# Row-tiled pairing of attention score matmuls and HGRN chunk-state matmuls, with the attention PSUM job order rescheduled

A Trainium2 kernel in raw Bass, reviewed for correctness before it was run.

## The reference

~~~python
import jax, jax.numpy as jnp
from jax import lax
import numpy as np
D_MODEL = 1024
BATCH = 1
SEQ = 512
DEPTH = 1
D_MIX = D_MODEL
D_HGRN = D_MIX // 2
HGRN_HEAD_DIM = 128
HGRN_HEADS = D_HGRN // HGRN_HEAD_DIM
HGRN_CHUNK = 64
D_ATTN = D_MIX - D_HGRN
ATTN_HEAD_DIM = 64
ATTN_HEADS = D_ATTN // ATTN_HEAD_DIM
DILATED_PATTERNS = ((128, 1), (512, 4), (2048, 16))
D_IN_PROJ = 4 * D_HGRN + 3 * D_ATTN
N_EXPERTS = 32
TOP_K = 4
D_EXPERT = D_MODEL
SWIGLU_ALPHA = 1.702
SWIGLU_LIMIT = 7.0
MOE_BLOCK = 128
NORM_EPS = 1e-6
kernel_name = 'hymba_hgrn2_dilated_moe_block'
def _rmsnorm(x, g):
    xf = x.astype(jnp.float32)
    r = lax.rsqrt(jnp.mean(xf * xf, axis=-1, keepdims=True) + NORM_EPS)
    return (xf * r).astype(x.dtype) * g
def _head_rmsnorm(o, g, n_heads):
    B, S, W = o.shape
    of = o.astype(jnp.float32).reshape(B, S, n_heads, W // n_heads)
    of = of * lax.rsqrt(jnp.mean(of * of, axis=-1, keepdims=True) + NORM_EPS)
    return of.reshape(B, S, W).astype(o.dtype) * g
def _hgrn2(q, f_logit, v, lb):
    B, S, H, K = q.shape
    C = HGRN_CHUNK
    NC = S // C
    f = lb + (1.0 - lb) * jax.nn.sigmoid(f_logit)
    log_f = jnp.log(f)
    k = 1.0 - f
    def to_chunks(t):
        return t.reshape(B, NC, C, H, t.shape[-1]).transpose(1, 0, 3, 2, 4)
    causal = jnp.tril(jnp.ones((C, C), dtype=bool))
    def step(state, inp):
        qc, kc, vc, gc = inp
        b = jnp.cumsum(gc, axis=2)
        o_inter = jnp.einsum('bhtk,bhkv->bhtv', qc * jnp.exp(b), state)
        diff = b[:, :, :, None, :] - b[:, :, None, :, :]
        decay = jnp.exp(jnp.where(causal[:, :, None], diff, -jnp.inf))
        scores = jnp.einsum('bhtk,bhsk,bhtsk->bhts', qc, kc, decay)
        o_intra = jnp.einsum('bhts,bhsv->bhtv', scores, vc)
        b_last = b[:, :, -1:, :]
        new_state = (jnp.exp(b_last[:, :, 0, :])[..., None] * state
                     + jnp.einsum('bhsk,bhsv->bhkv', kc * jnp.exp(b_last - b), vc))
        return new_state, o_inter + o_intra
    V = v.shape[-1]
    s0 = jnp.zeros((B, H, K, V), jnp.float32)
    _, o = lax.scan(step, s0, (to_chunks(q), to_chunks(k), to_chunks(v), to_chunks(log_f)))
    return o.transpose(1, 0, 3, 2, 4).reshape(B, S, H * V)
def _dilated_pattern(q, k, v, window, dil):
    B, S, H, Dh = q.shape
    blk = window // dil
    span = dil * blk
    L = -(-S // span) * span
    M = L // dil
    nb = M // blk
    def to_classes(t):
        t = jnp.pad(t, ((0, 0), (0, L - S), (0, 0), (0, 0)))
        return t.reshape(B, M, dil, H, Dh).transpose(0, 2, 1, 3, 4).reshape(B, dil, nb, blk, H, Dh)
    def with_prev(t):
        prev = jnp.pad(t, ((0, 0), (0, 0), (1, 0), (0, 0), (0, 0), (0, 0)))[:, :, :-1]
        return jnp.concatenate([prev, t], axis=3)
    qc = to_classes(q)
    kw = with_prev(to_classes(k))
    vw = with_prev(to_classes(v))
    s = jnp.einsum('brnqhd,brnkhd->brnhqk', qc, kw) * (Dh ** -0.5)
    qi = jnp.arange(blk)[:, None]
    ki = jnp.arange(2 * blk)[None, :]
    dist = qi + blk - ki
    band = (dist >= 0) & (dist <= blk)
    has_prev = (jnp.arange(nb) > 0)[:, None, None] | (ki >= blk)[None]
    mask = band[None] & has_prev
    s = jnp.where(mask[None, None, :, None], s, -jnp.inf)
    m = jnp.max(s, axis=-1, keepdims=True)
    p = jnp.exp(s - m)
    den = jnp.sum(p, axis=-1)
    den_q = jnp.transpose(den, (0, 1, 2, 4, 3))
    o = jnp.einsum('brnhqk,brnkhd->brnqhd', p, vw) / den_q[..., None]
    lse = jnp.transpose(m[..., 0], (0, 1, 2, 4, 3)) + jnp.log(den_q)
    def from_classes(t):
        t = t.reshape((B, dil, M) + t.shape[4:])
        t = jnp.moveaxis(t, 1, 2)
        return t.reshape((B, L) + t.shape[3:])[:, :S]
    return from_classes(o), from_classes(lse)
def _dilated_mixture(q, k, v):
    outs = []
    lses = []
    for window, dil in DILATED_PATTERNS:
        o_p, lse_p = _dilated_pattern(q, k, v, window, dil)
        outs.append(o_p)
        lses.append(lse_p)
    wts = jax.nn.softmax(jnp.stack(lses, axis=0), axis=0)
    return jnp.sum(jnp.stack(outs, axis=0) * wts[..., None], axis=0)
def _clamped_swiglu(u):
    glu = jnp.minimum(u[..., ::2], SWIGLU_LIMIT)
    lin = jnp.clip(u[..., 1::2], -SWIGLU_LIMIT, SWIGLU_LIMIT)
    return glu * jax.nn.sigmoid(SWIGLU_ALPHA * glu) * (lin + 1.0)
def _moe(h, router_w, router_b, w_up, b_up, w_down, b_down):
    N, D = h.shape
    NK = N * TOP_K
    logits = (h @ router_w + router_b).astype(jnp.float32)
    top_vals, top_idx = lax.top_k(logits, TOP_K)
    gates = jax.nn.softmax(top_vals, axis=-1)
    flat_e = top_idx.reshape(-1)
    flat_tok = jnp.arange(NK, dtype=jnp.int32) // TOP_K
    order = jnp.argsort(flat_e)
    sorted_e = flat_e[order]
    sorted_tok = flat_tok[order]
    counts = jnp.bincount(flat_e, length=N_EXPERTS)
    padded = (counts + MOE_BLOCK - 1) // MOE_BLOCK * MOE_BLOCK
    pad_end = jnp.cumsum(padded)
    pad_start = pad_end - padded
    start = jnp.cumsum(counts) - counts
    dest = pad_start[sorted_e] + jnp.arange(NK, dtype=jnp.int32) - start[sorted_e]
    R = NK + N_EXPERTS * MOE_BLOCK
    NB = R // MOE_BLOCK
    xbuf = jnp.zeros((R, D), h.dtype).at[dest].set(h[sorted_tok])
    block_e = jnp.clip(jnp.searchsorted(pad_end, jnp.arange(NB) * MOE_BLOCK, side='right'),
                       0, N_EXPERTS - 1)
    def expert_block(args):
        xb, e = args
        u = xb @ w_up[e] + b_up[e]
        return _clamped_swiglu(u) @ w_down[e] + b_down[e]
    ybuf = lax.map(expert_block, (xbuf.reshape(NB, MOE_BLOCK, D), block_e)).reshape(R, D)
    y = ybuf[dest] * gates.reshape(-1)[order][:, None].astype(ybuf.dtype)
    return jnp.zeros((N, D), h.dtype).at[sorted_tok].add(y)
def setup_inputs(seed: int = 0) -> dict:
    key = jax.random.key(seed)
    ks = jax.random.split(key, 16)
    f32 = jnp.float32
    nrm = lambda k, shape, scale: jax.random.normal(k, shape, f32) * scale
    return {
        'x': jax.random.normal(ks[0], (BATCH, SEQ, D_MODEL), f32),
        'norm1_g': 1.0 + nrm(ks[1], (DEPTH, D_MODEL), 0.02),
        'w_in': nrm(ks[2], (DEPTH, D_MODEL, D_IN_PROJ), D_MODEL ** -0.5),
        'hgrn_lb_logits': nrm(ks[3], (DEPTH + 1, D_HGRN), 0.5),
        'hgrn_norm_g': 1.0 + nrm(ks[4], (DEPTH, D_HGRN), 0.02),
        'attn_norm_g': 1.0 + nrm(ks[5], (DEPTH, D_ATTN), 0.02),
        'w_out': nrm(ks[6], (DEPTH, D_MIX, D_MODEL), D_MIX ** -0.5),
        'norm2_g': 1.0 + nrm(ks[7], (DEPTH, D_MODEL), 0.02),
        'router_w': nrm(ks[8], (DEPTH, D_MODEL, N_EXPERTS), D_MODEL ** -0.5),
        'router_b': nrm(ks[9], (DEPTH, N_EXPERTS), 0.01),
        'w_up': nrm(ks[10], (DEPTH, N_EXPERTS, D_MODEL, 2 * D_EXPERT), D_MODEL ** -0.5),
        'b_up': nrm(ks[11], (DEPTH, N_EXPERTS, 2 * D_EXPERT), 0.01),
        'w_down': nrm(ks[12], (DEPTH, N_EXPERTS, D_EXPERT, D_MODEL), D_EXPERT ** -0.5),
        'b_down': nrm(ks[13], (DEPTH, N_EXPERTS, D_MODEL), 0.01),
        'final_norm_g': 1.0 + nrm(ks[14], (D_MODEL,), 0.02),
    }
def reference(x, norm1_g, w_in, hgrn_lb_logits, hgrn_norm_g, attn_norm_g, w_out, norm2_g,
              router_w, router_b, w_up, b_up, w_down, b_down, final_norm_g):
    B, S, D = x.shape
    f32 = jnp.float32
    lb_all = jnp.cumsum(jax.nn.softmax(hgrn_lb_logits.astype(f32), axis=0), axis=0)
    splits = [D_HGRN, 2 * D_HGRN, 3 * D_HGRN, 4 * D_HGRN, 4 * D_HGRN + D_ATTN, 4 * D_HGRN + 2 * D_ATTN]
    for l in range(DEPTH):
        h = _rmsnorm(x, norm1_g[l])
        proj = h @ w_in[l]
        hq, hf, hi, hg, aq, ak, av = jnp.split(proj, splits, axis=-1)
        lb = lb_all[l].reshape(HGRN_HEADS, HGRN_HEAD_DIM)
        to_h = lambda t: t.astype(f32).reshape(B, S, HGRN_HEADS, HGRN_HEAD_DIM)
        o_a = _hgrn2(to_h(hq), to_h(hf), to_h(hi), lb).astype(x.dtype)
        o_a = _head_rmsnorm(o_a, hgrn_norm_g[l], HGRN_HEADS) * jax.nn.silu(hg)
        to_a = lambda t: t.astype(f32).reshape(B, S, ATTN_HEADS, ATTN_HEAD_DIM)
        o_b = _dilated_mixture(to_a(aq), to_a(ak), to_a(av)).reshape(B, S, D_ATTN).astype(x.dtype)
        o_b = _head_rmsnorm(o_b, attn_norm_g[l], ATTN_HEADS)
        x = x + jnp.concatenate([o_a, o_b], axis=-1) @ w_out[l]
        h2 = _rmsnorm(x, norm2_g[l]).reshape(B * S, D)
        x = x + _moe(h2, router_w[l], router_b[l], w_up[l], b_up[l], w_down[l], b_down[l]).reshape(B, S, D)
    return _rmsnorm(x, final_norm_g)
_drawn_inputs = setup_inputs
def setup_inputs(seed=0):
    import zlib
    import numpy as np
    out = dict(_drawn_inputs(seed))
    spreads = {}
    factors = {'hgrn_norm_g': 3.163, 'b_up': 8.0, 'b_down': 8.0, 'final_norm_g': 2.872}
    for name, (base, spread) in spreads.items():
        noise = np.random.default_rng([zlib.crc32(name.encode()), seed]).standard_normal(out[name].shape)
        drawn = base * np.exp(spread * noise) if base else spread * noise
        out[name] = __import__('jax').numpy.asarray(drawn.astype(out[name].dtype))
    for name, factor in factors.items():
        out[name] = (out[name] * factor).astype(out[name].dtype)
    return out
~~~

## The kernel before

This version passed the check below.

Parts that the change does not touch are left out, as marked.

~~~python
import math
from contextlib import ExitStack
import numpy as np
import concourse.bass as bass
from concourse import mybir
F32 = mybir.dt.float32
F32R = mybir.dt.float32r
I32 = mybir.dt.int32
ALU = mybir.AluOpType
ACT = mybir.ActivationFunctionType
AX = mybir.AxisListType
P = 128
SEQ = 512
TT = SEQ // P
D = 1024
DK = D // P
HALF = D // 2
HH = 4
AH = 8
DH = HALF // AH
CH = 32
NCH = SEQ // CH
NE = 32
TOPK = 4
NF = 2 * D
EPS = 1e-6
ALPHA = 1.702
LIMIT = 7.0
SILU_LIMIT = ALPHA * LIMIT / (1.0 + math.exp(-ALPHA * LIMIT))
PATTERNS = ((128, 1), (512, 4), (2048, 16))
MAXX = 16
NEG = -1e30
RAW = 12
SPL = 6
UPC = DK
DNC = DK // 2
NC = UPC + DNC
PH = P // 2
PAIRS = (NE - 4) // 2
SMALLS = (NE - 2) // 2
def shape_constants():
# ... lines 42 to 49 left out
    for delta in range(TT - 1, -1, -1):
# ... lines 51 to 54 left out
        blocks.append(np.where(count > 0, np.log(np.maximum(count, 1)) * DH ** 0.5, NEG))
    cols["pairs"] = np.concatenate(blocks, 1)
    cols["chunk_causal"] = ((p // CH == f // CH) & (p <= f)) * 1.0
    cols["chunk_go"] = np.broadcast_to((np.arange(SEQ) % CH != 0)[None, :], (P, SEQ)) * 1.0
    cols["tile_go"] = np.broadcast_to((np.arange(TT * NE) % NE != 0)[None, :], (P, TT * NE)) * 1.0
    cols["free"] = np.concatenate([p >= 2, np.where(p < 2, p, 0)], 1) * 1.0
# ... lines 61 to 69 left out
def hybrid_moe_block(nc, x, norm1_g, w_in, lb_logits, hgrn_g, attn_g, w_out, norm2_g, router_w,
# ... lines 71 to 75 left out
    normed_dram = nc.dram_tensor("normed_rows", (SEQ + P, D), F32, kind="Internal").ap()
    acc_dram = nc.dram_tensor("residual_rows", (SEQ + P, D), F32, kind="Internal").ap()
    ctx = ExitStack()
    with ctx:
        sems = {}
        def S(name):
            if name not in sems:
                sems[name] = ctx.enter_context(nc.semaphore(name))
# ... lines 84 to 90 left out
        CW = max(b for _, b in where.values())
        C = at("shape_consts", [P, CW])
# ... lines 93 to 104 left out
        CNT = at("counts_i", [P, 2 * MAXX + 8], I32)
# ... lines 106 to 109 left out
        X = at("x_rows", [P, TT, D])
        ht0 = top[0]
        HT = at("h_T", [P, DK, SEQ])
# ... lines 113 to 115 left out
        F = at("f_T", [P, HH, SEQ])
        K = at("k_T", [P, HH, SEQ])
        Q = at("q_T", [P, HH, SEQ])
        g0 = top[0]
        G = at("gate_T", [P, HH, SEQ])
        v0 = top[0]
        V = at("v_rows", [P, TT, HALF])
        AQ = at("aq_T", [P, 4, SEQ])
        AK = at("ak_T", [P, 4, SEQ])
        AV = at("av_rows", [P, TT, HALF])
        oa0 = top[0]
        OA = at("attn_rows", [P, TT, HALF])
        rw_sb = at("router_w_sb", [P, DK, NE])
        hg0 = top[0]
        QE = at("q_mid", [P, 2, SEQ])
        KE = at("k_mid", [P, 2, SEQ])
        QB = at("q_start", [P, 2, SEQ])
        KD = at("k_end", [P, 2, SEQ])
        B = at("log_decay", [P, SEQ])
        DD = at("decay_to_mid", [P, SEQ])
        DE = at("decay_to_end", [P, SEQ])
        KDT = at("k_end_rows", [P, 2, TT, P])
        A = at("intra_T", [P, 2, TT, P])
        ST = at("states", [P, NCH, P])
        R = at("o_norm", [P, SEQ])
        RM = at("o_mean", [P, SEQ])
        RN = at("o_newton", [P, SEQ])
        SQ = at("o_sq", [P, SEQ])
        vec_rows = at("vec_rows", [24, P])
        HX = over("h_high", [P, DK, SEQ], ht0, F32R)
        HL = over("h_low", [P, DK, SEQ], shared, F32R)
        WPH = over("w_in_high", [P, 4, DK, P], wb0, F32R)
        WPL = over("w_in_low", [P, 4, DK, P], wb0 + 16384, F32R)
        WPR = over("w_in_raw", [P, 2, DK, P], oa0)
        XN = over("x_scaled", [P, TT, D], fk0)
        junk = over("x_sq", [P, D], g0)
        ZR = over("zero_rows", [P, D], hg0)
        E = over("scores", [P, 2, 1280], fk0)
        PTs = over("probs_T", [P, 2, 1280], fk0 + 10240)
        osq = over("attn_sq", [P, TT, DH], fk0 + 20480)
        assert fk0 + 20480 + 1024 <= g0
        H2T = HT[:, 0:HH, :].rearrange("p k s -> p (k s)").rearrange("p (b k m) -> p b k m", b=2, m=P)
# ... lines 158 to 160 left out
        LG = over("router_work", [P, 8, TT * NE], oa0)
        assert v0 + 20480 + 12288 <= oa0 and oa0 + 8192 <= hg0
        top[0] = hg0
        end = top[0] + 46 * 1024 + 512
        assert end <= nc.sbuf_usable_end, (end, nc.sbuf_usable_end)
        slot_at = [(hg0 if n < 6 else fk0 - 6 * 8192 if n < 9 else fk0 - RAW * 8192) + n * 8192 for n in range(RAW)]
        raw = [over(f"w_raw{n}", [P, NF], slot_at[n]) for n in range(RAW)]
        wl = [over(f"w_low{n}", [P, NF], slot_at[n], F32R) for n in range(RAW)]
# ... lines 169 to 172 left out
        XG = at("gathered", [P, D])
# ... lines 174 to 176 left out
        GL = at("glu", [P, D])
        LN = at("lin", [P, D])
        SG = at("sig", [P, D])
# ... lines 180 to 183 left out
        Y = at("y_rows", [P, D])
        BSU = at("bias_sel_up", [64, P], F32R)
        BSD = at("bias_sel_down", [64, P], F32R)
        BSU2 = at("bias_sel_up_half", [64, P], F32R)
        BSD2 = at("bias_sel_down_half", [64, P], F32R)
        ID = at("expert_ids", [P, NE + 1], I32)
        ES = at("bias_row_at", [64, NE + 1])
        small_row = at("small_row", [P, NE])
        IDXG = at("gather_rows", [P, 1], I32)
        IDXS = at("scatter_rows", [P, 1], I32)
        assert top[0] <= fk0 - 3 * 8192
        SEL = over("slot_sel", [P, TT, P], y0)
        FU = over("up_fold", [P, NF], gl0 + 4096, F32R)
        FY = over("down_fold", [P, D], y0, F32R)
        FM = over("fold", [P, P], fm0, F32R)
# ... lines 199 to 201 left out
        TA = over("turn_sel", [P, TOPK, TT, P], gl0 + 4096)
        TB = over("turn_vals", [P, TOPK, TT, NE, 2], gl0)
        TW = over("turn_work", [P, TOPK, TT, NE], al0)
        TP = over("turn_pos_work", [P, TOPK, TT, NE], al0 + 2048)
        XF = over("final_rows", [P, TT, D], shared)
        GF = over("final_g_rows", [P, D], shared + 16384)
        YF = over("final_out", [P, TT, D], shared + 16384 + 4096)
        PS = ctx.enter_context(nc.psum_tensor("psum", [P, 8, 512], F32))
# ... lines 210 to 217 left out
        ssa, ra = small[:, 96:128], small[:, 128:160]
        dec = small[:, 160:192]
        rtmp = small[:, 192:224]
        top8 = small[:, 224:256].rearrange("p (t n) -> p t n", n=8)
        rt = small[:, 256:264].rearrange("p (a t) -> p a t", t=TT)
        itf = small[:, 264:280]
        warm = small[:, 280:283]
        key_col, rank, is_small, place = (small[0:NE, 112 + n:113 + n] for n in range(4))
        key_row, diag, perm = LG[:, 6, 0:NE], LG[:, 6, NE:2 * NE], LG[:, 6, 2 * NE:3 * NE + 1]
        twice = LG[:, 1, 0:2 * NE]
        turn_pos = small[:, 96:112]
        counts = small[:, 288:320]
        jobs = [("vec",)] + [("hT", k) for k in range(DK)]
        for g in ("f", "q", "v"):
            jobs += [(g, j) for j in range(4)]
        BETWEEN = ("g", "aq", "ak", "av")
        for h in range(HH):
            g = BETWEEN[h]
            kv = [("kv", h, j) for j in range(4)]
            jobs += [("kdT", h), ("sc", h)] + ([(g, 0)] + kv if g != "av" else kv + [(g, 0)])
            jobs += [(g, 1), ("o", h), (g, 2), ("ss", h), (g, 3)]
        jobs += [("qk", 0, i) for i in range(TT)]
        for h in range(AH):
            if h + 1 < AH:
                jobs += [("qk", h + 1, i) for i in range(TT)]
            jobs += [("xa", n) for n in ([h - 1] if 1 <= h < AH - 1 else [])]
            jobs += [("pt", h, c) for c in range(3)] + [("pv", h)]
        LATE_SHARES = (2 * TT - 2, 2 * TT - 1)
        jobs += [("xa", n) for n in LATE_SHARES]
        jobs += [("oT", j) for j in range(4)]
        for i in range(TT + 2):
            jobs += [("x2", i, n) for n in range(2) if i < TT]
            jobs += [("h2T", i - 1, n) for n in range(2) if 1 <= i <= TT]
            jobs += [("lg", i - 2) for _ in range(1) if i >= 2]
        jobs += [("pos",)]
        number = {name: n for n, name in enumerate(jobs)}
        uses = [len([n for n in range(len(jobs)) if n % 8 == b]) for b in range(8)]
        bank_full = [S(f"bank_full{b}") for b in range(8)]
        bank_free = [S(f"bank_free{b}") for b in range(8)]
        def bank(*name):
            return PS[:, number[name] % 8, :]
        def full(eng, *name):
            n = number[name]
            eng.wait_ge(bank_full[n % 8], n // 8 + 1)
        def freed(eng, *name):
            n = number[name]
            eng.wait_ge(bank_free[n % 8], n // 8 + 1)
        def free_sem(*name):
            return bank_free[number[name] % 8]
        def full_sem(*name):
            return bank_full[number[name] % 8]
        GROUPS = {"f": 1, "g": 3, "q": 0, "v": 2, "aq": 4, "ak": 5, "av": 6}
        GORDER = ["f", "q", "v", "g", "aq", "ak", "av"]
        def used(eng, c):
            g = GORDER[c // 4]
            full(eng, g, 3 if g in ("v", "av") else c % 4)
        KB = {0: 0, 1: 512, 3: 896, 2: 1024}
        EOFF = [128 * i * (i + 1) // 2 for i in range(TT)]
        U = PS[:, 0:4, :]
        Yp = PS[:, 4:6, :]
        T = PS[:, 6:8, :].rearrange("p b (k m) -> p (b k) m", m=P)
# ... lines 279 to 292 left out
        class Chunks:
# ... lines 294 to 301 left out
            def starts(self, n):
                return self.off + n if self.mul == 0 else NC + n
        CHUNKS = [("up", c) for c in range(UPC)] + [("down", c) for c in range(DNC)]
        FIRST = Chunks(0, 0, 0)
        SECOND = Chunks(0, 0, UPC)
        END = Chunks(0, 0, UPC + NC * (NE - 1))
        THIRD = Chunks(0, 0, UPC + NC)
        LAST = Chunks(0, 0, UPC + NC * (NE - 2))
# ... lines 310 to 320 left out
        LAST_A = use_x(NE)
        OVER = LAST_A + 1
        block = ctx.enter_context(nc.Block())
        @block.sync
        def _(sp):
# ... lines 326 to 347 left out
            for n in range(2):
                sp.dma_start(Wb[:, n, :, :], w_out[:, n * 512:(n + 1) * 512].rearrange("(k p) n -> p k n", p=P)
                             ).then_inc(S(f"w_out{n}"), 16)
            sp.dma_start(X[:, :, :], xv).then_inc(S("x_again"), 16)
            def load(q, n, m, e):
                kind, c = CHUNKS[n]
                if q.starts(m) >= RAW:
                    sp.wait_ge(chunk_used, q.count(m, 1 - RAW))
                if kind == "up":
                    src = w_up[bass.ds(e, 1), c * P:(c + 1) * P, :].rearrange("e p n -> p (e n)")
                    dst = raw[q.slot(m, RAW)][:, :]
                else:
                    src = w_down[bass.ds(e, 1), 2 * c * P:2 * (c + 1) * P, :].rearrange("e (p t) n -> p (e t n)", t=2)
                    dst = raw[q.slot(m, RAW)][:, :]
                sp.dma_start(dst, src).then_inc(raw_landed[q.slot(m, RAW)], 16)
            def step(q, e_up, e_down, first=0):
                for n in range(first, NC):
                    e = e_up if n < UPC else e_down
                    if e is not None:
                        load(q, n, n if e_up is not None else n - UPC, e)
            freed(sp, "o", HH - 1)
            for n in range(6):
                load(FIRST, n, n, 0)
            sp.wait_ge(S("attn_read"), AH)
            sp.dma_start(G2[:, :], norm2_g.to_broadcast([P, D])).then_inc(S("g2_in"), 16)
            sp.dma_start(bias_raw[0:NE, 0:NF], b_up).then_inc(S("bias_in"), 16)
# ... lines 374 to 473 left out
        def hgrn_exps(act, h):
# ... lines 475 to 483 left out
            act.activation(QB[:, b, :], B[:, :], ACT.Exp).then_inc(S("exps"), 1)
            act.activation(dec[:, NCH * b:NCH * (b + 1)], B[:, CH - 1::CH], ACT.Exp).then_inc(S("exps"), 1)
        @block.scalar
        def _(act):
# ... lines 488 to 723 left out
        def _(dve):
# ... lines 725 to 781 left out
            def chunked(ap):
                return ap.rearrange("p (c s) -> p c s", s=CH)
            def decays(h):
                if h == 0:
                    dve.wait_ge(S("log_f"), HH)
                else:
                    dve.wait_ge(S("exps"), 5 * h)
                link(dve.tensor_tensor_scan(B[:, :], cst("chunk_go"), F[:, h, :], 0.0, ALU.mult, ALU.add))
                bc = chunked(B[:, :])
                mid = bc[:, :, CH // 2 - 1:CH // 2].broadcast_to([P, NCH, CH])
                end = bc[:, :, CH - 1:CH].broadcast_to([P, NCH, CH])
                dve.tensor_tensor(chunked(DE[:, :]), end, bc, ALU.subtract).then_inc(S("decays"), 1)
                dve.tensor_tensor(chunked(DD[:, :]), bc, mid, ALU.subtract).then_inc(S("decays"), 1)
# ... lines 795 to 807 left out
            for h in range(HH):
# ... lines 809 to 817 left out
                for j in range(4):
                    full(dve, "kv", h, j)
                if h:
                    full(dve, "o", h - 1)
                for c in range(1, NCH):
                    kv = bank("kv", h, (c - 1) % 4)[:, (c - 1) // 4 * P:(c - 1) // 4 * P + P]
                    if c == 1:
                        ins = dve.tensor_copy(ST[:, 1, :], kv)
                    else:
                        ins = dve.scalar_tensor_tensor(ST[:, c, :], ST[:, c - 1, :],
                                                       dec[:, NCH * b + c - 1:NCH * b + c], kv, ALU.mult, ALU.add)
                    if c >= NCH - 4:
                        last = {NCH - 4: 3, NCH - 3: 0, NCH - 2: 1, NCH - 1: 2}[c]
                        ins.then_inc(free_sem("kv", h, last), 1)
                        if c < NCH - 1:
                            freed(dve, "kv", h, last)
                    else:
                        link(ins)
                if h + 1 < HH:
# ... lines 837 to 852 left out
                if h == 0:
                    gate(3)
                else:
                    freed(dve, "g", h)
                if h + 1 < HH:
                    w_low(19 + 4 * h)
            def masked_max(h):
                for i in range(TT):
                    full(dve, "qk", h, i)
                    n = TT * (h % 2) + i
                    if h >= 2:
                        full(dve, "pt", h - 2, 2)
                    dve.tensor_tensor_reduce(E[:, h % 2, EOFF[i]:EOFF[i] + P * (i + 1)], bank("qk", h, i)[:, 0:P * (i + 1)],
                                             cst("pairs")[:, (TT - 1 - i) * P:], 1.0, -3e38, ALU.add, ALU.max,
                                             mx[:, n:n + 1]).then_inc(free_sem("qk", h, i), 1)
                    freed(dve, "qk", h, i)
                    dve.tensor_scalar(nmx[:, n:n + 1], mx[:, n:n + 1], -DH ** -0.5, None, ALU.mult
                                      ).then_inc(S("neg_max"), 1)
            def add_share(*name):
                i, n = (name[1] // 2, name[1] % 2) if name[0] == "xa" else name[1:]
                full(dve, *name)
                dve.tensor_tensor(X[:, i, n * 512:(n + 1) * 512], X[:, i, n * 512:(n + 1) * 512], bank(*name), ALU.add
                                  ).then_inc(free_sem(*name), 1)
            masked_max(0)
            for h in range(AH):
                if h + 1 < AH:
                    masked_max(h + 1)
                if 1 <= h < AH - 1:
                    if h == 1:
                        dve.wait_ge(S("x_again"), 16)
                    add_share("xa", h - 1)
                full(dve, "pt", h, 1)
                if h >= 2:
                    full(dve, "pv", h - 2)
                dve.tensor_copy(PTs[:, h % 2, 512:1024], bank("pt", h, 1)).then_inc(free_sem("pt", h, 1), 1)
                dve.wait_ge(S("probs"), TT * (h + 1))
                b = TT * (h % 2)
                link(dve.reciprocal(rden[:, b:b + TT], den[:, b:b + TT]))
                full(dve, "pv", h)
                dve.tensor_tensor(OA[:, :, h * DH:(h + 1) * DH], bank("pv", h)[:, 0:TT * DH].rearrange("p (t d) -> p t d", d=DH),
                                  spread(rden[:, b:b + TT], DH), ALU.mult).then_inc(free_sem("pv", h), 1)
                freed(dve, "pv", h)
                oh = OA[:, :, h * DH:(h + 1) * DH]
                link(dve.tensor_tensor(osq[:, :, :], oh, oh, ALU.mult))
                link(dve.tensor_reduce(ssa[:, TT * h:TT * (h + 1)], osq[:, :, :], AX.X, ALU.add))
            mean_eps(ssa, ssa, DH)
            link(refined(ra, ssa, rtmp[:, 0:AH * TT]))
            for h in range(AH):
                oh = OA[:, :, h * DH:(h + 1) * DH]
                dve.tensor_tensor(oh, oh, spread(ra[:, TT * h:TT * (h + 1)], DH), ALU.mult).then_inc(S("attn_read"), 1)
            dve.wait_ge(S("bias_in"), 64)
            dve.tensor_copy(bias_hl[:, :], bias_raw[:, :]).then_inc(S("bias_high"), 1)
            dve.wait_ge(S("bias_high"), 1)
            link(dve.tensor_tensor(bias_hl[NE:2 * NE, :], bias_raw[NE:2 * NE, :], bias_hl[NE:2 * NE, :].bitcast(F32), ALU.subtract))
            for n in LATE_SHARES:
                add_share("xa", n)
            dve.wait_ge(S("g2_in"), 16)
            for i in range(TT + 2):
                if i < TT:
                    for n in range(2):
                        freed(dve, "xa", 2 * i + n)
                        add_share("x2", i, n)
                    dve.wait_ge(S("ss2"), i + 1)
                    r, mean = r2[:, i:i + 1], ss2[:, i:i + 1]
                    mean_eps(mean, mean, D)
                    link(refined(r, mean, rtmp[:, 0:1]))
                    dve.scalar_tensor_tensor(H2[:, i, :], X[:, i, :], r, G2[:, :], ALU.mult, ALU.mult
# ... lines 920 to 926 left out
                if i >= 2:
                    full(dve, "lg", i - 2)
                    tile = slice((i - 2) * NE, (i - 1) * NE)
                    dve.tensor_copy(LG[:, 0, tile], bank("lg", i - 2)[:, 0:NE]).then_inc(free_sem("lg", i - 2), 1)
                    freed(dve, "lg", i - 2)
# ... lines 932 to 1017 left out
            def make_sel(col, offset=None):
                for i in range(TT):
                    p_col = pos_t[:, i, bass.ds(col, 1)]
                    if offset is None:
                        ins = dve.tensor_scalar(SEL[:, i, :], cst("iota"), p_col, None, ALU.is_equal)
                    else:
                        ins = dve.tensor_scalar(SEL[:, i, :], cst("iota"), p_col, offset, ALU.subtract, ALU.is_equal)
                    ins.then_inc(sel_ready, 1)
# ... lines 1026 to 1160 left out
        def _(pe):
            def begin(*name):
                n = number[name]
                if n >= 8:
                    pe.wait_ge(bank_free[n % 8], n // 8)
                return bank(*name)
            def blocks_of(o):
                return o.rearrange("p (t m) -> p t m", m=P)
            def blocks(*name):
                return blocks_of(begin(*name))
            pe.wait_ge(S("c_in"), 16)
            pe.wait_ge(S("vec_in"), 64)
            pe.transpose(begin("vec")[:, 0:24], vec_rows[:, :], ident[0:24, 0:24]).then_inc(full_sem("vec"), 1)
            for k in range(DK):
                o = blocks("hT", k)
                for i in range(TT):
                    if i < TT // 2:
                        pe.wait_ge(S("xn"), i + 1)
                    else:
                        pe.wait_ge(S("xn_rest"), i + 1 - TT // 2)
                    ins = pe.transpose(o[:, i, :], XN[:, i, k * P:(k + 1) * P], ident)
                ins.then_inc(full_sem("hT", k), 1)
            def project(g, j):
                c = 4 * GORDER.index(g) + j
                rows = g in ("v", "av")
                pe.wait_ge(S("w_in_low"), c - j + 4 if rows else c + 1)
                o = begin(g, j)
                for k in range(DK):
                    if c == 0:
                        freed(pe, "hT", k)
                    for h_part, w_part in ((HL, WPH), (HX, WPH), (HX, WPL)):
                        if rows:
                            ins = pe.matmul(blocks_of(o), h_part[:, k, j * P:(j + 1) * P], w_part[:, :, k, :],
                                            start=(k == 0 and h_part is HL), stop=(k == DK - 1 and w_part is WPL))
                        else:
                            ins = pe.matmul(o, w_part[:, j, k, :], h_part[:, k, :],
                                            start=(k == 0 and h_part is HL), stop=(k == DK - 1 and w_part is WPL))
                ins.then_inc(full_sem(g, j), 1)
            for g in ("f", "q", "v"):
                for j in range(4):
                    project(g, j)
            def hgrn_inputs(h):
                b = h % 2
                pe.wait_ge(S("qk_scaled"), 4 * (h + 1))
                o = blocks("kdT", h)
                for i in range(TT):
                    ins = pe.transpose(o[:, i, :], KD[:, b, i * P:(i + 1) * P], ident)
                ins.then_inc(full_sem("kdT", h), 1)
                o = blocks("sc", h)
                for i in range(TT):
                    s = slice(i * P, (i + 1) * P)
                    ins = pe.matmul(o[:, i, :], KE[:, b, s], QE[:, b, s], start=True, stop=True)
                ins.then_inc(full_sem("sc", h), 1)
                if BETWEEN[h] != "av":
                    project(BETWEEN[h], 0)
                freed(pe, "kdT", h)
                if h == 0:
                    for j in range(4):
                        freed(pe, "v", j)
                for j in range(4):
                    o = blocks("kv", h, j)
                    r = slice(j * CH, (j + 1) * CH)
                    for i in range(TT):
                        ins = pe.matmul(o[:, i, :], KDT[r, b, i, :], V[r, i, h * P:(h + 1) * P], start=True, stop=True)
                    ins.then_inc(full_sem("kv", h, j), 1)
                if BETWEEN[h] == "av":
                    project(BETWEEN[h], 0)
                project(BETWEEN[h], 1)
            def hgrn_outputs(h):
                b = h % 2
                o = begin("o", h)
                freed(pe, "sc", h)
                freed(pe, "kv", h, 2)
                for i in range(TT):
                    s = slice(i * P, (i + 1) * P)
                    ins = pe.matmul(o[:, s], V[:, i, h * P:(h + 1) * P], A[:, b, i, :], start=(i == 0), stop=False,
                                    skip_group_check=True)
                for c in range(1, NCH):
                    s = slice(c * CH, (c + 1) * CH)
                    ins = pe.matmul(o[:, s], ST[:, c, :], QB[:, b, s], start=False, stop=(c == NCH - 1),
                                    skip_group_check=True)
                ins.then_inc(full_sem("o", h), 1)
                project(BETWEEN[h], 2)
                o = begin("ss", h)
                pe.wait_ge(S("o_sq"), h + 1)
                pe.matmul(o, ones, SQ[:, :], start=True, stop=True).then_inc(full_sem("ss", h), 1)
                project(BETWEEN[h], 3)
            for h in range(HH):
                hgrn_inputs(h)
                hgrn_outputs(h)
            def attn_scores(h):
                if h == 0:
                    for j in range(4):
                        freed(pe, "aq", j)
                        freed(pe, "ak", j)
                        freed(pe, "av", j)
                r = slice(DH * (h % 2), DH * (h % 2) + DH)
                for i in range(TT):
                    ins = pe.matmul(begin("qk", h, i)[:, 0:(i + 1) * P], AQ[r, h // 2, i * P:(i + 1) * P],
                                    AK[r, h // 2, 0:(i + 1) * P], start=True, stop=True)
                    ins.then_inc(full_sem("qk", h, i), 1)
            def hgrn_share(n):
                if n == 0:
                    for h in range(HH):
                        freed(pe, "o", h)
                    pe.wait_ge(S("w_out0"), 16)
                    pe.wait_ge(S("w_out1"), 16)
                i = n // 2
                o = begin("xa", n)
                for k in range(HH):
                    ins = pe.matmul(o, G[:, k, i * P:(i + 1) * P], Wb[:, n % 2, k, :], start=(k == 0), stop=(k == HH - 1))
                ins.then_inc(full_sem("xa", n), 1)
            attn_scores(0)
            for h in range(AH):
                if h + 1 < AH:
                    attn_scores(h + 1)
                if 1 <= h < AH - 1:
                    hgrn_share(h - 1)
                pe.wait_ge(S("probs"), TT * (h + 1))
                for c, tiles in enumerate(((0,), (1, 3), (2,))):
                    o = begin("pt", h, c)
                    for kt in tiles:
                        for i in range(kt, TT):
                            a = KB[kt] - KB[tiles[0]] + (i - kt) * P
                            e0 = EOFF[i] + kt * P
                            ins = pe.transpose(o[:, a:a + P], E[:, h % 2, e0:e0 + P], ident)
                    ins.then_inc(full_sem("pt", h, c), 1)
                o = begin("pv", h)
                for c in range(3):
                    freed(pe, "pt", h, c)
                for i in range(TT):
                    for kt in range(i + 1):
                        a = KB[kt] + (i - kt) * P
                        ins = pe.matmul(o[:, i * DH:(i + 1) * DH], PTs[:, h % 2, a:a + P], AV[:, kt, h * DH:(h + 1) * DH],
                                        start=(kt == 0), stop=(kt == i))
                ins.then_inc(full_sem("pv", h), 1)
            for n in LATE_SHARES:
                hgrn_share(n)
            pe.wait_ge(S("attn_read"), AH)
            for j in range(4):
                o = blocks("oT", j)
                for i in range(TT):
                    ins = pe.transpose(o[:, i, :], OA[:, i, j * P:(j + 1) * P], ident)
                ins.then_inc(full_sem("oT", j), 1)
            for j in range(4):
                freed(pe, "oT", j)
            pe.wait_ge(S("rw_in"), 16)
            pe.wait_ge(S("rb_in"), 16)
            for i in range(TT + 2):
                for n in range(2):
                    if i < TT:
                        o = begin("x2", i, n)
                        for k in range(HH, DK):
                            ins = pe.matmul(o, HT[:, k, i * P:(i + 1) * P], Wb[:, n, k, :], start=(k == HH), stop=(k == DK - 1))
                        ins.then_inc(full_sem("x2", i, n), 1)
                for n in range(2):
                    if 1 <= i <= TT:
                        pe.wait_ge(S("h2_rows"), i)
                        o = blocks("h2T", i - 1, n)
                        for k in range(4):
                            c = (4 * n + k) * P
                            ins = pe.transpose(o[:, k, :], H2[:, i - 1, c:c + P], ident)
                        ins.then_inc(full_sem("h2T", i - 1, n), 1)
                if i >= 2:
                    o = begin("lg", i - 2)[:, 0:NE]
                    for n in range(2):
                        freed(pe, "h2T", i - 2, n)
                    for k in range(DK):
                        pe.matmul(o, H2T[:, (i - 2) % 2, k, :], rw_sb[:, k, :], start=(k == 0), stop=False)
                    ins = pe.matmul(o, ones[0:1, :], rb_row[0:1, :], start=False, stop=True)
                    ins.then_inc(full_sem("lg", i - 2), 1)
            pe.wait_ge(S("selected"), 1)
            o = begin("pos")
            sel = LG[:, 2, :].rearrange("p (t e) -> p t e", e=NE)
            counts_of = o[:, 0:(TT + 1) * NE].rearrange("p (t e) -> p t e", e=NE)
            pe.matmul(o[:, 0:(TT + 1) * NE], cst("before"), LG[:, 2:4, :].rearrange("p n e -> p (n e)")[:, 0:(TT + 1) * NE],
                      start=True, stop=False, skip_group_check=True)
            for t in range(TT):
                ins = pe.matmul(counts_of[:, t + 1:, :], ones, sel[:, t:t + 1, :].broadcast_to([P, TT - t, NE]), start=False,
                                stop=(t == TT - 1), skip_group_check=True)
            ins.then_inc(full_sem("pos"), 1)
            def select(n, use, col):
                pe.wait_ge(sel_ready, n * TT + TT)
# ... lines 1344 to 1356 left out
            def order():
                pe.wait_ge(order_ready, 1)
                pe.matmul(Yflat[:, 0:NE], cst("tok")[0:NE, 0:1].broadcast_to([NE, P]), perm[0:NE, 0:NE], start=True, stop=True)
                pe.matmul(Yflat[0:64, 64:64 + NE + 1], twice[0:NE, :], perm[0:NE, :], start=True, stop=True)
                pe.matmul(Yflat[:, 128:128 + NE], ones[0:NE, :], diag[0:NE, :], start=True, stop=True).then_inc(S("order_full"), 1)
            def x_transposed(g, use, rows=P):
                pe.wait_ge(gathered, (g + 1) * 16)
# ... lines 1364 to 1378 left out
            def products(o, passes, width, first=False, last=False):
                for n, (x_part, w_part) in enumerate(passes):
                    for j in range(width // 512):
                        ins = pe.matmul(o[:, j, :], x_part, w_part[:, j * 512:(j + 1) * 512], start=(first and n == 0),
                                        stop=(last and n == len(passes) - 1))
                return ins
            def passes(high, low, w_high, w_low):
# ... lines 1386 to 1388 left out
            def up(p, sel=None):
# ... lines 1390 to 1393 left out
                for j in range(4):
                    pe.matmul(U[:, j, :], (BSU if sel is None else sel)[:, :], bias_hl[:, j * 512:(j + 1) * 512], start=True, stop=False)
            def up_chunk(q, c):
                pe.wait_ge(wl_ready, q.count(c, 1))
# ... lines 1398 to 1403 left out
            def up_fold(fold):
                pe.wait_ge(u_half, fold + 1)
                for j in range(4):
                    ins = pe.matmul(U[:, j, :], FM[PH:P, :], FU[PH:P, j * 512:(j + 1) * 512], start=False, stop=True, skip_group_check=True)
                ins.then_inc(u_folded, 1)
            def down(p, a_use):
# ... lines 1410 to 1412 left out
            def down_chunk(q, m, c):
                pe.wait_ge(wl_ready, q.count(m, 1))
                s = q.slot(m, SPL)
                for t in range(2):
                    k, w = 2 * c + t, slice(t * D, (t + 1) * D)
                    ins = products(Yp, passes(ah[:, k, :], al[:, k, :], wh[:, s, w], wl[q.slot(m, RAW)][:, w]), D, first=(k == 0))
                ins.then_inc(chunk_used, 1)
            def down_bias(p):
                pe.wait_ge(bsd_ready, p + 1)
                for j in range(2):
                    ins = pe.matmul(Yp[:, j, :], BSD[:, :], bias_hl[:, NF + j * 512:NF + (j + 1) * 512], start=False, stop=True)
                ins.then_inc(y_full, 1)
            def down_bias_half(p):
                pe.wait_ge(bsd_ready, p + 1)
                for j in range(2):
                    pe.matmul(Yp[:, j, :], BSD2[:, :], bias_hl[:, NF + j * 512:NF + (j + 1) * 512], start=True, stop=False)
            def down_chunk_half(q, m, c):
                pe.wait_ge(wl_ready, q.count(m, 1))
                s = q.slot(m, SPL)
                for t in range(2):
                    k, w = 2 * c + t, slice(t * D, (t + 1) * D)
                    ins = products(Yp, half_passes(ah[:, k, :], wh[:, s, w], wl[q.slot(m, RAW)][:, w]), D, last=(k == DK - 1))
                ins.then_inc(chunk_used, 1)
            def down_fold(fold):
                pe.wait_ge(y_half, fold + 1)
                for j in range(2):
                    ins = pe.matmul(Yp[:, j, :], FM[PH:P, :], FY[PH:P, j * 512:(j + 1) * 512], start=False, stop=True, skip_group_check=True)
                ins.then_inc(y_full, 1)
            def big_step(p, q, half_before, more=True):
                up(p)
                for c in range(UPC):
                    up_chunk(q, c)
                    if c == 1:
                        a_transposed(p - 1, use_a(p - 1), PH if half_before else P)
                down(p - 1, use_a(p - 1))
                if half_before:
                    down_bias_half(p - 1)
                for c in range(DNC):
                    if half_before:
                        down_chunk_half(q, UPC + c, c)
                    else:
                        down_chunk(q, UPC + c, c)
                    if c == 0 and more:
                        x_transposed(p + 1, use_x(p + 1), PH)
                if not half_before:
# ... lines 1458 to 1516 left out
def kernel(**inputs):
# ... lines 1518 to 1525 left out
    args = [nc.dram_tensor(name, a.shape, mybir.dt.from_np(a.dtype), kind="ExternalInput").ap() for name, a in arrays.items()]
    out = nc.dram_tensor("out", (1, SEQ, D), F32, kind="ExternalOutput").ap()
# ... lines 1528 to 1531 left out
~~~

## The change

The change places matmuls that use different row groups of the PE array next to each other so that they can overlap. The two 64-row heads of an attention pair now alternate score matmuls, and the four 32-row chunk products `kv` are interleaved by tile. The job list that hands out the eight PSUM banks is rewritten so that a whole pair of heads is scored at once, two heads ahead of use. The row-max work and the `xa` output-projection shares on the Vector engine move to match.

~~~diff
--- before.py
+++ after.py
@@ -235,14 +235,18 @@
             g = BETWEEN[h]
             kv = [("kv", h, j) for j in range(4)]
             jobs += [("kdT", h), ("sc", h)] + ([(g, 0)] + kv if g != "av" else kv + [(g, 0)])
             jobs += [(g, 1), ("o", h), (g, 2), ("ss", h), (g, 3)]
-        jobs += [("qk", 0, i) for i in range(TT)]
+        def pair_scores(h):
+            return [("qk", g, i) for g in (h, h + 1) for i in range(TT)]
+        jobs += pair_scores(0)
+        SHARES = {1: 0, 2: 1, 3: 2, 4: 3, 5: 4, 6: 5}
         for h in range(AH):
-            if h + 1 < AH:
-                jobs += [("qk", h + 1, i) for i in range(TT)]
-            jobs += [("xa", n) for n in ([h - 1] if 1 <= h < AH - 1 else [])]
             jobs += [("pt", h, c) for c in range(3)] + [("pv", h)]
+            if h % 2 == 0 and h + 2 < AH:
+                jobs += pair_scores(h + 2)
+            if h in SHARES:
+                jobs += [("xa", SHARES[h])]
         LATE_SHARES = (2 * TT - 2, 2 * TT - 1)
         jobs += [("xa", n) for n in LATE_SHARES]
         jobs += [("oT", j) for j in range(4)]
         for i in range(TT + 2):
@@ -873,15 +877,10 @@
                 full(dve, *name)
                 dve.tensor_tensor(X[:, i, n * 512:(n + 1) * 512], X[:, i, n * 512:(n + 1) * 512], bank(*name), ALU.add
                                   ).then_inc(free_sem(*name), 1)
             masked_max(0)
+            masked_max(1)
             for h in range(AH):
-                if h + 1 < AH:
-                    masked_max(h + 1)
-                if 1 <= h < AH - 1:
-                    if h == 1:
-                        dve.wait_ge(S("x_again"), 16)
-                    add_share("xa", h - 1)
                 full(dve, "pt", h, 1)
                 if h >= 2:
                     full(dve, "pv", h - 2)
                 dve.tensor_copy(PTs[:, h % 2, 512:1024], bank("pt", h, 1)).then_inc(free_sem("pt", h, 1), 1)
@@ -890,12 +889,18 @@
                 link(dve.reciprocal(rden[:, b:b + TT], den[:, b:b + TT]))
                 full(dve, "pv", h)
                 dve.tensor_tensor(OA[:, :, h * DH:(h + 1) * DH], bank("pv", h)[:, 0:TT * DH].rearrange("p (t d) -> p t d", d=DH),
                                   spread(rden[:, b:b + TT], DH), ALU.mult).then_inc(free_sem("pv", h), 1)
+                if h + 2 < AH:
+                    masked_max(h + 2)
                 freed(dve, "pv", h)
                 oh = OA[:, :, h * DH:(h + 1) * DH]
                 link(dve.tensor_tensor(osq[:, :, :], oh, oh, ALU.mult))
                 link(dve.tensor_reduce(ssa[:, TT * h:TT * (h + 1)], osq[:, :, :], AX.X, ALU.add))
+                if h in SHARES:
+                    if SHARES[h] == 0:
+                        dve.wait_ge(S("x_again"), 16)
+                    add_share("xa", SHARES[h])
             mean_eps(ssa, ssa, DH)
             link(refined(ra, ssa, rtmp[:, 0:AH * TT]))
             for h in range(AH):
                 oh = OA[:, :, h * DH:(h + 1) * DH]
@@ -1216,14 +1221,15 @@
                 freed(pe, "kdT", h)
                 if h == 0:
                     for j in range(4):
                         freed(pe, "v", j)
-                for j in range(4):
-                    o = blocks("kv", h, j)
-                    r = slice(j * CH, (j + 1) * CH)
-                    for i in range(TT):
-                        ins = pe.matmul(o[:, i, :], KDT[r, b, i, :], V[r, i, h * P:(h + 1) * P], start=True, stop=True)
-                    ins.then_inc(full_sem("kv", h, j), 1)
+                kv = [blocks("kv", h, j) for j in range(4)]
+                for i in range(TT):
+                    for j in range(4):
+                        r = slice(j * CH, (j + 1) * CH)
+                        ins = pe.matmul(kv[j][:, i, :], KDT[r, b, i, :], V[r, i, h * P:(h + 1) * P], start=True, stop=True)
+                        if i == TT - 1:
+                            ins.then_inc(full_sem("kv", h, j), 1)
                 if BETWEEN[h] == "av":
                     project(BETWEEN[h], 0)
                 project(BETWEEN[h], 1)
             def hgrn_outputs(h):
@@ -1253,13 +1259,13 @@
                     for j in range(4):
                         freed(pe, "aq", j)
                         freed(pe, "ak", j)
                         freed(pe, "av", j)
-                r = slice(DH * (h % 2), DH * (h % 2) + DH)
                 for i in range(TT):
-                    ins = pe.matmul(begin("qk", h, i)[:, 0:(i + 1) * P], AQ[r, h // 2, i * P:(i + 1) * P],
-                                    AK[r, h // 2, 0:(i + 1) * P], start=True, stop=True)
-                    ins.then_inc(full_sem("qk", h, i), 1)
+                    for g in (h, h + 1):
+                        r = slice(DH * (g % 2), DH * (g % 2) + DH)
+                        pe.matmul(begin("qk", g, i)[:, 0:(i + 1) * P], AQ[r, h // 2, i * P:(i + 1) * P],
+                                  AK[r, h // 2, 0:(i + 1) * P], start=True, stop=True).then_inc(full_sem("qk", g, i), 1)
             def hgrn_share(n):
                 if n == 0:
                     for h in range(HH):
                         freed(pe, "o", h)
@@ -1271,12 +1277,8 @@
                     ins = pe.matmul(o, G[:, k, i * P:(i + 1) * P], Wb[:, n % 2, k, :], start=(k == 0), stop=(k == HH - 1))
                 ins.then_inc(full_sem("xa", n), 1)
             attn_scores(0)
             for h in range(AH):
-                if h + 1 < AH:
-                    attn_scores(h + 1)
-                if 1 <= h < AH - 1:
-                    hgrn_share(h - 1)
                 pe.wait_ge(S("probs"), TT * (h + 1))
                 for c, tiles in enumerate(((0,), (1, 3), (2,))):
                     o = begin("pt", h, c)
                     for kt in tiles:
@@ -1293,8 +1295,12 @@
                         a = KB[kt] + (i - kt) * P
                         ins = pe.matmul(o[:, i * DH:(i + 1) * DH], PTs[:, h % 2, a:a + P], AV[:, kt, h * DH:(h + 1) * DH],
                                         start=(kt == 0), stop=(kt == i))
                 ins.then_inc(full_sem("pv", h), 1)
+                if h % 2 == 0 and h + 2 < AH:
+                    attn_scores(h + 2)
+                if h in SHARES:
+                    hgrn_share(SHARES[h])
             for n in LATE_SHARES:
                 hgrn_share(n)
             pe.wait_ge(S("attn_read"), AH)
             for j in range(4):
~~~

## The check

The check is the build for the chip, then a run in the instruction-level simulator with its race detector on. The run must end, and the outputs must be finite and agree with the reference within bounds. The ways it can end:

A. it passes
B. a data race: two accesses to the same memory (SBUF, PSUM or DRAM) that nothing orders, a PSUM bank conflict among them
C. a semaphore race: a wait that different increments can meet, or an increment or clear that is not ordered with a wait and can change what the wait sees
D. deadlock or hang: instructions wait on each other for ever, whether the build finds the cycle, the simulator stops, or the run times out
E. NaN or inf turns up in an output or on the way
F. wrong values: finite, but they differ from the reference by more than the check allows
G. a read of memory that was never written or still holds another tile's data, or an access out of bounds
H. the build refuses the kernel: no space, an operand or instruction that the hardware rules do not allow, or a check of the builder such as low-precision accumulation
I. the chip stops the program with an error

## The review, before the run

**Interleaved `kv` matmuls.** Each `j` keeps its own bank, since the four jobs have consecutive numbers. Row tiles that run side by side therefore never write one bank, which the Trainium skill's page "PSUM — Partial Sum Buffer" requires. Each full increment sits on that bank's last matmul (`i == TT - 1`). All four `begin` waits now come first, but DVE already waited for all four banks before using any, so no new dependency appears. Safe.

**SBUF reuse in attention.**
- `E[:, h % 2]` is rewritten by `masked_max(h + 2)` only after `full(dve, "pt", h-2, 2)` inside that function, which follows the last transpose of the old probabilities. Safe.
- `nmx` is covered by the same wait, because PE passes `probs` before those transposes. Safe.
- `den` is read by the linked reciprocal before the later `masked_max` raises `neg_max`. Safe.
- `PTs` keeps its `full(dve, "pv", h - 2)` wait on the DVE copy. Safe.
- The `x_again` wait still precedes the first `add_share`. Safe.

**Semaphore order per bank.** PE issues the pair out of job order, but the eight jobs of a pair occupy eight different banks. Each bank's increments therefore stay in order.

**Bank numbering.** This is the doubtful place. `vec`, `hT`, and f/q/v take jobs 0–20, and the four HGRN heads take 12 each, so attention starts at job 69:

| Jobs | Numbers |
|---|---|
| qk0, qk1 | 69–76 |
| pt0, pv0 | 77–79, 80 |
| qk2, qk3 | 81–84, 85–88 |
| pt1, pv1, xa0 | 89–91, 92, 93 |
| pt2, pv2 | 94–96, 97 |
| qk4, qk5 | 98–101, 102–105 |
| xa1 | 106 |
| pt3, pv3, xa2 | 107–109, 110, 111 |

A pair holds all eight banks. Until DVE runs the odd head's `masked_max`, only the even head's four banks come back. The odd head's `masked_max` runs one DVE iteration later, after that iteration's `full(dve, "pv", h)`. So at most four jobs may stand between the pair and that point: three `pt` and one `pv`.

For h=1 this fits. pt1 and pv1 (89–92) reuse the banks of qk2 (81–84), which `masked_max(2)` frees in DVE iteration 0.

For h=3 it does not. The share `xa1` follows the pair and takes the first qk4 bank: 106 reuses 98. Then pt3 reuses 99–101, and pv3 (110) falls on bank 6, whose previous user is 102, `("qk", 5, 0)`. `begin("pv", 3)` waits for `bank_free[6] >= 13`. The thirteenth increment comes from `masked_max(5)`, the only place that frees `qk`.

DVE calls `masked_max(5)` in iteration h=3, below `full(dve, "pv", h)` and the `OA` multiply. It is stuck on `full(dve, "pv", 3)`, which needs PE's pv3 matmuls. PE waits for DVE to free qk5's first bank, and DVE waits for PE to fill pv3. No other engine can supply either increment, so the cycle is certain.

The same pattern recurs at h=5: `xa3` is 124, pv5 is 128, and bank 0 belongs to 120, `("qk", 7, 0)`.

The old order avoided this because `masked_max(h + 1)` came before the `pt` and `pv` waits of head h. Placing the even-head share before `pair_scores(h + 2)` in the job list and on PE would give pv3 the last qk4 bank. DVE would then also need `add_share` ahead of `masked_max(h + 2)`. Running the odd head's `masked_max` before the `pv` wait would also break the cycle.

**Numerics.** The arithmetic is the same products and sums, only issued in another order, so no value changes are expected. No shape or dtype changes.

Least trusted place: `begin("pv", 3)` against `masked_max(5)`.

Chances: A 2%, B 1%, C 1%, D 94%, E 0%, F 1%, G 0%, H 1%, I 0%.

Forecast: D.

## The result

The version deadlocked.

~~~text
DeadlockException: Deadlock detected!
simulate(): machine quiescent with 6 timeline(s) still parked — deadlock:
  core 0 I-1525: parked on SemWait { wait: SyncWait { sync_type: semaphore, id: 100, ant_name: Some("bank_full0"), wait_mode: sem_ge_imm, wait_value: Some(15), wait_reg: None }, receive_overhead_ns: 4 }
  core 0 I-242: parked on SemWait { wait: SyncWait { sync_type: semaphore, id: 172, ant_name: Some("attn_read"), wait_mode: sem_ge_imm, wait_value: Some(8), wait_reg: None }, receive_overhead_ns: 0 }
  core 0 I-2761: parked on SemWait { wait: SyncWait { sync_type: semaphore, id: 106, ant_name: Some("bank_full6"), wait_mode: sem_ge_imm, wait_value: Some(14), wait_reg: None }, receive_overhead_ns: 7 }
  core 0 I-2763: parked on DeviceAcquire { device: Engine { engine: DVE, component: WAIT_STAGE }, role: OTHER, parts: DeviceParts { mask: 65535, mode: 0 } }
  core 0 I-4851: parked on SemWait { wait: SyncWait { sync_type: semaphore, id: 114, ant_name: Some("bank_free6"), wait_mode: sem_ge_imm, wait_value: Some(13), wait_reg: None }, receive_overhead_ns: 12 }
  core 0 I-874: parked on SemWait { wait: SyncWait { sync_type: semaphore, id: 175, ant_name: Some("rows_out"), wait_mode: sem_ge_imm, wait_value: Some(128), wait_reg: None }, receive_overhead_ns: 8 }
  Core 0: PE waits for ACT, ACT waits for PE.
  The program has branches, so an instruction said to be still to come may never run.
  Core 0: PE is stuck at I-4851 (EventSemaphore, just before kernel.py:1296): bank_free6 (Sem114) is 12 and must be >= 13. ACT I-1577 (Activation, kernel.py:583) would add 1, but comes 31 instructions after I-1525, where ACT is stuck; 7 more instructions would add to it.
  Core 0: ACT is stuck at I-1525 (EventSemaphore, just before kernel.py:577): bank_full0 (Sem100) is 14 and must be >= 15. PE I-4873 (Matmult, kernel.py:1288) would add 1, but comes 20 instructions after I-4851, where PE is stuck; 6 more instructions would add to it.
  Core 0: SP is stuck at I-242 (DMACopy, kernel.py:376): attn_read (Sem172) is 0 and must be >= 8. DVE I-2897 (TensorTensor, kernel.py:907) would add 1, but comes 92 instructions after I-2761, where DVE is stuck; 7 more instructions would add to it.
  Core 0: PL is stuck at I-874 (EventSemaphore, just before kernel.py:431): rows_out (Sem175) is 0 and must be >= 128. SP I-252 (DMACopy, kernel.py:389) would add 16, but comes 9 instructions after I-242, where SP is stuck; 7 more instructions would add to it.
[cut]
~~~

## The repair

A later version passed the same check. Against the failing version:

~~~diff
--- before.py
+++ after.py
@@ -236,22 +236,22 @@
             kv = [("kv", h, j) for j in range(4)]
             jobs += [("kdT", h), ("sc", h)] + ([(g, 0)] + kv if g != "av" else kv + [(g, 0)])
             jobs += [(g, 1), ("o", h), (g, 2), ("ss", h), (g, 3)]
         def pair_scores(h):
             return [("qk", g, i) for g in (h, h + 1) for i in range(TT)]
         jobs += pair_scores(0)
         SHARES = {1: 0, 2: 1, 3: 2, 4: 3, 5: 4, 6: 5}
         for h in range(AH):
             jobs += [("pt", h, c) for c in range(3)] + [("pv", h)]
+            if h in SHARES:
+                jobs += [("xa", SHARES[h])]
             if h % 2 == 0 and h + 2 < AH:
                 jobs += pair_scores(h + 2)
-            if h in SHARES:
-                jobs += [("xa", SHARES[h])]
         LATE_SHARES = (2 * TT - 2, 2 * TT - 1)
         jobs += [("xa", n) for n in LATE_SHARES]
         jobs += [("oT", j) for j in range(4)]
         for i in range(TT + 2):
             jobs += [("x2", i, n) for n in range(2) if i < TT]
             jobs += [("h2T", i - 1, n) for n in range(2) if 1 <= i <= TT]
             jobs += [("lg", i - 2) for _ in range(1) if i >= 2]
         jobs += [("pos",)]
         number = {name: n for n, name in enumerate(jobs)}
@@ -884,28 +884,30 @@
                 if h >= 2:
                     full(dve, "pv", h - 2)
                 dve.tensor_copy(PTs[:, h % 2, 512:1024], bank("pt", h, 1)).then_inc(free_sem("pt", h, 1), 1)
                 dve.wait_ge(S("probs"), TT * (h + 1))
                 b = TT * (h % 2)
                 link(dve.reciprocal(rden[:, b:b + TT], den[:, b:b + TT]))
                 full(dve, "pv", h)
                 dve.tensor_tensor(OA[:, :, h * DH:(h + 1) * DH], bank("pv", h)[:, 0:TT * DH].rearrange("p (t d) -> p t d", d=DH),
                                   spread(rden[:, b:b + TT], DH), ALU.mult).then_inc(free_sem("pv", h), 1)
-                if h + 2 < AH:
-                    masked_max(h + 2)
                 freed(dve, "pv", h)
                 oh = OA[:, :, h * DH:(h + 1) * DH]
                 link(dve.tensor_tensor(osq[:, :, :], oh, oh, ALU.mult))
                 link(dve.tensor_reduce(ssa[:, TT * h:TT * (h + 1)], osq[:, :, :], AX.X, ALU.add))
+                if h % 2 == 1 and h + 2 < AH:
+                    masked_max(h + 2)
                 if h in SHARES:
                     if SHARES[h] == 0:
                         dve.wait_ge(S("x_again"), 16)
                     add_share("xa", SHARES[h])
+                if h % 2 == 0 and h + 2 < AH:
+                    masked_max(h + 2)
             mean_eps(ssa, ssa, DH)
             link(refined(ra, ssa, rtmp[:, 0:AH * TT]))
             for h in range(AH):
                 oh = OA[:, :, h * DH:(h + 1) * DH]
                 dve.tensor_tensor(oh, oh, spread(ra[:, TT * h:TT * (h + 1)], DH), ALU.mult).then_inc(S("attn_read"), 1)
             dve.wait_ge(S("bias_in"), 64)
             dve.tensor_copy(bias_hl[:, :], bias_raw[:, :]).then_inc(S("bias_high"), 1)
             dve.wait_ge(S("bias_high"), 1)
             link(dve.tensor_tensor(bias_hl[NE:2 * NE, :], bias_raw[NE:2 * NE, :], bias_hl[NE:2 * NE, :].bitcast(F32), ALU.subtract))
@@ -1290,22 +1292,22 @@
                 o = begin("pv", h)
                 for c in range(3):
                     freed(pe, "pt", h, c)
                 for i in range(TT):
                     for kt in range(i + 1):
                         a = KB[kt] + (i - kt) * P
                         ins = pe.matmul(o[:, i * DH:(i + 1) * DH], PTs[:, h % 2, a:a + P], AV[:, kt, h * DH:(h + 1) * DH],
                                         start=(kt == 0), stop=(kt == i))
                 ins.then_inc(full_sem("pv", h), 1)
+                if h in SHARES:
+                    hgrn_share(SHARES[h])
                 if h % 2 == 0 and h + 2 < AH:
                     attn_scores(h + 2)
-                if h in SHARES:
-                    hgrn_share(SHARES[h])
             for n in LATE_SHARES:
                 hgrn_share(n)
             pe.wait_ge(S("attn_read"), AH)
             for j in range(4):
                 o = blocks("oT", j)
                 for i in range(TT):
                     ins = pe.transpose(o[:, i, :], OA[:, i, j * P:(j + 1) * P], ident)
                 ins.then_inc(full_sem("oT", j), 1)
             for j in range(4):
~~~

## Which parts matter

Each of these was run through the same check:

- only the part of the repair at lines 903 to 903 (from `mean_eps(ssa, ssa, DH)`) of the failing version: failed with a data race ("PsumBankConflict: PSUM bank conflict (core 0): DVE READ(psum) and the earlier PE WRITE(psum) both use PSUM bank 1, partitions 0-31, and nothing orders them: the earlier instruction is PE instruction #921 and engine DVE is only synchronized with PE instructions through #916. Two engines may not access one 2048-byte PSUM bank within the same 32-partition quadrant at the same time, reads included and whether or not their bytes overlap (here partitions 0-127 on PE and 0-127 on DVE): the bank is one single-ported RAM per partition and the hardware does not ar")
- the repair without its part at lines 893 to 894 (from `if h + 2 < AH:`) of the failing version: failed with a data race ("PsumBankConflict: PSUM bank conflict (core 0): DVE READ(psum) and the earlier PE WRITE(psum) both use PSUM bank 1, partitions 0-31, and nothing orders them: the earlier instruction is PE instruction #921 and engine DVE is only synchronized with PE instructions through #916. Two engines may not access one 2048-byte PSUM bank within the same 32-partition quadrant at the same time, reads included and whether or not their bytes overlap (here partitions 0-127 on PE and 0-127 on DVE): the bank is one single-ported RAM per partition and the hardware does not ar")
- only the part of the repair at lines 245 to 248 (from `if h % 2 == 0 and h + 2 < AH:`) of the failing version: deadlocked, as before
- only the part of the repair at lines 893 to 894 (from `if h + 2 < AH:`) of the failing version: deadlocked, as before
- only the part of the repair at lines 1299 to 1302 (from `if h % 2 == 0 and h + 2 < AH:`) of the failing version: deadlocked, as before
- the repair without its part at lines 245 to 248 (from `if h % 2 == 0 and h + 2 < AH:`) of the failing version: deadlocked, as before

## Why

**The fault.** The change puts a pair of heads, eight `qk` jobs, into the job list at once. For heads 2 and 4 it adds a share job after that pair: `jobs += [("xa", SHARES[h])]`. Attention starts at job 69, and a job's bank is its number modulo 8.

| Jobs | Numbers |
|---|---|
| `qk` 4, `qk` 5 | 98–101, 102–105 |
| `xa` 1 | 106 |
| `pt` 3 | 107–109 |
| `pv` 3 | 110 |

`xa` 1 and `pt` 3 use up the four banks of head 4. `pv` 3 then takes bank 6, last held by job 102, `("qk", 5, 0)`.

- PE, trip h=3: `begin("pv", 3)` waits for `bank_free6 >= 110 // 8 = 13`. It comes before the matmuls that raise that bank's full count.
- DVE, trip h=3: `full(dve, "pv", h)` waits for `bank_full6 >= 14`. It comes before `masked_max(h + 2)`, that is `masked_max(5)`, which frees job 102.

PE therefore waits for DVE's `masked_max(5)`, and DVE waits for PE's `pv` 3.

The message agrees: PE is stuck with "bank_free6 (Sem114) is 12 and must be >= 13", and I-2761 is parked on `bank_full6` with value 14. The tool summarises the cycle as PE against ACT, because a later ACT instruction would also raise `bank_free6`. By job number the thirteenth increment belongs to DVE. ACT's wait, `bank_full0` at 15, is job 112, `("pt", 4, 0)`, which PE issues after `pv` 3, so ACT is downstream. SP and PL are downstream too.

Heads 0 to 2 pass. No even-head share stands between pair 2 and `pv` 1: job 92 reuses 84, `("qk", 2, 3)`, freed by `masked_max(2)` one trip earlier.

**The repair.** The job list and PE both put the share before the pair. `xa` 1 becomes 98 and the pair 99–106. `pv` 3 stays 110 and still reuses 102, but 102 is now `("qk", 4, 3)`, freed by `masked_max(4)` in trip h=2. The cycle is removed, not hidden.

The two moves belong together, and the runs bear this out:
- The list alone deadlocked. By the numbers, PE reaches `("qk", 5, 3)`, job 106, which needs bank 2 back from `xa` 1, and PE issues `xa` 1 only afterwards.
- The PE move alone, and the repair without the list move, deadlocked. PE starts `xa` 1, job 106, which needs job 98, `("qk", 4, 0)`, and PE issues that later.

**The DVE parts.** Lines 893–894 delete the old `masked_max`, and the insertions at 899 and 903 put it back for odd and even heads. Deleting alone deadlocked, since no `qk` bank of heads 2 to 7 is ever freed. Inserting at 903 alone, or keeping 893–894 beside the insertions, calls `masked_max(2)` twice in trip h=0. The second call reads bank 1, which was job 81 and has already been handed to job 89, `("pt", 1, 0)`. This explains the PSUM conflict on bank 1. Those two runs show a side effect of splitting the repair, not another fault in the failing version.

**Not settled.** No run has the list and PE moves with the DVE code untouched. By hand the cycle is gone there too: of that pair only `("qk", 5, 3)` waits for `xa` 1, and `masked_max(4)` needs only `("pt", 2, 2)` and head 4's jobs, which PE issues earlier. That would be a smaller repair, not run.

The interleaved `kv` matmuls and the paired row groups stay in the passing version.

## On a chip

The chip would hang as well. PE and DVE each wait for a semaphore count that the other would complete only later in its own instruction stream, and the Trainium skill's page "Debugging Trainium Hangs" lists unsatisfiable semaphore waits as a cause of kernel hangs. No chip run is shown.

## The review in hindsight

The review was right, in letter and in place. The deciding step was to number the jobs and follow one reuse: "pv3 (110) falls on bank 6, whose previous user is 102, `("qk", 5, 0)`", then to put `begin("pv", 3)` and `masked_max(5)` in each engine's code order. The predicted threshold of 13 is the one in the message. The list and PE move it proposed is the one in the repair.

One claim is weaker than stated: "DVE would then also need `add_share` ahead of `masked_max(h + 2)`". With the share at 98 and the pair at 99–106, only `("qk", 5, 3)` of that pair reuses the share's bank. In `attn_scores`, PE issues all of head 4's jobs before that one, so `masked_max(4)` can finish first and `add_share` can follow. The order of `for g in (h, h + 1)` inside `for i in range(TT)` shows this. No run tests that combination.

The recurrence it gives at h=5 follows from the same arithmetic, but the run never got there.

## What to carry to other kernels

When jobs take PSUM banks in rotation, renumber the whole list after any change of order. For each job write down the previous user of its bank, and check that the freeing of this user does not come behind, or depend on, the consumer's first wait on the new job.
A larger group of jobs issued ahead leaves less slack, and one extra job behind it can be enough to close a cycle.
When a job moves past others in the list, check the producer's issue order along with it: here either move alone deadlocked.
When a consumer call is moved, the deletion and the insertion are one edit, since the runs that kept both calls raced on a bank that had been handed on.
